# A change to a kernel

A Trainium2 kernel in raw Bass. Each change is traced through the code before it is run; then its result is given, and at the end why.

## The inputs

From the reference program:

~~~python
D_MODEL = 1024
BATCH = 1
SEQ = 256
DEPTH = 1
N_HEADS_A = 8
HEAD_DIM = 64
WIDTH_A = N_HEADS_A * HEAD_DIM
IDX_HEADS = 8
IDX_DIM = 64
TOPK_MAX = 256
N_HEADS_B = 8
WIDTH_B = N_HEADS_B * HEAD_DIM
N_BUCKETS = 32
MAX_DISTANCE = 128
PEER_HEADS = 8
N_KEYS = 128
N_EXPERTS = N_KEYS * N_KEYS
PEER_QDIM = 256
PEER_HALF = PEER_QDIM // 2
PEER_TOPK = 16
Q_BLOCK = 128
TOK_CHUNK = 128
EPS = 1e-6
IN_SPLIT_SIZES = (WIDTH_A, WIDTH_A, WIDTH_A,
                  IDX_HEADS * IDX_DIM, IDX_DIM, IDX_HEADS,
                  WIDTH_B, WIDTH_B, WIDTH_B,
                  D_MODEL, D_MODEL)
IN_WIDTH = 3 * WIDTH_A + IDX_HEADS * IDX_DIM + IDX_DIM + IDX_HEADS + 3 * WIDTH_B + 2 * D_MODEL
MEM_LEN = 256
CONV_CH = D_MODEL // 4
MOBA_WIDTH = D_MODEL // 2
N_MOBA_HEADS = MOBA_WIDTH // HEAD_DIM
GLA_WIDTH = D_MODEL // 4
N_GLA_HEADS = 4
GLA_DV = GLA_WIDTH // N_GLA_HEADS
GLA_DK = GLA_DV // 2
GLA_KEY_WIDTH = N_GLA_HEADS * GLA_DK
GLA_GATE_RANK = 16
GLA_CHUNK = 64
def setup_inputs(seed=0):
    out = dict(first_inputs(seed))
    for name, value in second_inputs(seed + 1).items():
        if name != "x":
            out[name + "_2"] = value
    return out
def setup_inputs(seed=0):
    import zlib
    import numpy as np
    out = dict(_drawn_inputs(seed))
    spreads = {}
    factors = {'b_ada': 3.869,
     'norm1_g': 3.13,
     'norm2_g': 2.907,
     'sc_conv_b_2': 6.102,
     'gla_b_gate_2': 8.0,
     'gla_norm_g_2': 4.015,
     'norm_xattn_g_2': 8.0,
     'norm_mem_g_2': 7.302,
     'ffn_conv_b_2': 23.552,
     'norm_ffn_g_2': 8.0}
    for name, (base, spread) in spreads.items():
        noise = np.random.default_rng([zlib.crc32(name.encode()), seed]).standard_normal(out[name].shape)
        drawn = base * np.exp(spread * noise) if base else spread * noise
        out[name] = __import__('jax').numpy.asarray(drawn.astype(out[name].dtype))
    for name, factor in factors.items():
        out[name] = (out[name] * factor).astype(out[name].dtype)
    return out
~~~

## The kernel

This version passes the check below. Parts that the changes do not touch are left out, as marked.

~~~python
import math
from contextlib import ExitStack
import numpy as np
import concourse.bass as bass
from concourse import mybir
from concourse.alu_op_type import AluOpType as ALU
ACT = mybir.ActivationFunctionType
F32 = mybir.dt.float32
U32 = mybir.dt.uint32
F32R = mybir.dt.float32r
AX = mybir.AxisListType.X
T = 256
NC = 2048
UNIT = 1024
NEG = -1.0e30
LOW = -3.0e38
GONE = -3.4e38
EPS = 1e-6
class Queues:
    def __init__(self, nc, ctx):
        self.nc = nc
        self.ctx = ctx
        self.names = ["tensor", "vector", "scalar", "gpsimd", "sync"]
        self.items = {n: [] for n in self.names}
        self.sems = {n: ctx.enter_context(nc.semaphore(f"done_{n}")) for n in self.names}
        self.count = {n: 0 for n in self.names}
        self.nload = 0
    def do(self, eng, fn, *after, inc=True, apart=False):
        if eng != "tensor" and not apart:
            after = after + ((eng, self.sems[eng], self.count[eng]),)
        self.items[eng].append((after, fn, self.sems[eng] if inc else None, 1))
        if inc:
            self.count[eng] += 1
        return (eng, self.sems[eng], self.count[eng])
    def load(self, eng, out, in_, *after):
        self.nload += 1
        sem = self.ctx.enter_context(self.nc.semaphore(f"dma{self.nload}"))
        return self.dma(eng, out, in_, sem, 1, *after)
    def dma(self, eng, out, in_, sem, nth, *after):
        e = self.engine(eng)
        self.items[eng].append((after, lambda: e.dma_start(out, in_), sem, 16))
        return (f"dma {id(sem)}", sem, 16 * nth)
    def engine(self, n):
        return {"tensor": self.nc.tensor, "vector": self.nc.vector, "scalar": self.nc.scalar,
                "gpsimd": self.nc.gpsimd, "sync": self.nc.sync}[n]
    def emit(self, eng, handle):
        seen = {}
        for after, fn, sem, by in self.items[eng]:
            for m in after:
                if m is None:
                    continue
                who, s, v = m
                if v > 0 and seen.get(who, 0) < v:
                    handle.wait_ge(s, v)
                    seen[who] = v
            ins = fn()
            if sem is not None:
                ins.then_inc(sem, by)
def build(nc, A, out, scratch):
    with ExitStack() as ctx:
        q = Queues(nc, ctx)
        V, S, G, TE = nc.vector, nc.scalar, nc.gpsimd, nc.tensor
        def sb(name, shape, dt=F32, where=ctx):
            return where.enter_context(nc.sbuf_tensor(name, shape, dt))
# ... lines 65 to 67 left out
        H = sb("H", [128, 2, 8, T], F32R)
# ... lines 69 to 74 left out
        banks = [ctx.enter_context(nc.psum_tensor(f"bank{i}", [128, 512], F32)) for i in range(8)]
# ... lines 76 to 78 left out
        def take():
            assert len(held) < 8
            while bank_at[0] % 8 in held:
                bank_at[0] += 1
            i = bank_at[0] % 8
            bank_at[0] += 1
            held.add(i)
            return i
        def free(b, mark):
            bank_free[b] = mark
            held.discard(b)
        def room(n=1):
            return 8 - len(held) >= n + 2
        ident = cst[:, 0:128]
        ones = cst[:, 128:256]
# ... lines 94 to 97 left out
        def dve(fn, *after, **k):
            return q.do("vector", fn, *after, **k)
        def act(fn, *after, **k):
            return q.do("scalar", fn, *after, **k)
        def pool(fn, *after, **k):
            return q.do("gpsimd", fn, *after, **k)
        def pe(fn, *after, **k):
            return q.do("tensor", fn, *after, **k)
        def mm(o, l, r, start, stop, *after, inc=False):
            return pe(lambda: TE.matmul(o, l, r, start=start, stop=stop, skip_group_check=True), *after, inc=inc)
        def mm3(o, l, r, start, stop, *after, inc=False):
            mm(o, l[0], r[0], start, False, *after)
            mm(o, l[0], r[1], False, False)
            return mm(o, l[1], r[0], False, stop, inc=inc)
        jobs = []
        def spawn(gen):
            jobs.append(gen)
        def pump(conc=3):
            for g in list(jobs[:conc]):
                if next(g, "end") == "end":
                    jobs.remove(g)
        def drain():
            while jobs:
                pump()
        slot_ap, slot_sem, slot_uses, slot_free = [], [], [], []
        sets = {}
        def add_slots(name, aps):
            sets[name] = list(range(len(slot_ap), len(slot_ap) + len(aps)))
            for ap in aps:
                slot_sem.append(ctx.enter_context(nc.semaphore(f"slot{len(slot_ap)}")))
                slot_ap.append(ap)
                slot_uses.append(0)
                slot_free.append(())
# ... lines 131 to 133 left out
        AB = ringb[:, 2:4, :].rearrange("p a b -> p (a b)")
        queue, loaded, ready, turn = [], [], [], {}
        limit = [0]
        ahead = [4]
        share = [0]
        part = {}
        bufs = [(split[:, i, 0, :], split[:, i, 1, :]) for i in range(3)]
        buf_free = [(i, None) for i in range(3)]
        closed = set()
        def add_bufs(t, n, *after):
            for i in range(n):
                buf_free.append((len(bufs), after[0] if after else None))
                bufs.append((t[:, i, 0, :], t[:, i, 1, :]))
        def close_bufs():
            closed.update(range(3, len(bufs)))
            buf_free[:] = [x for x in buf_free if x[0] not in closed]
        def plan(name, n, where, kind="split", width=UNIT):
            for i in range(n):
                j = part.get(name, 0)
                part[name] = j + 1
                queue.append((name, j, width, where, kind))
        def fetch():
            if len(loaded) == limit[0]:
                return False
            name, j, width, where, kind = queue[len(loaded)]
            ss = sets[where]
            s = ss[turn.get(where, 0) % len(ss)]
            if slot_free[s] is None:
                return False
            turn[where] = turn.get(where, 0) + 1
            slot_uses[s] += 1
            w = A[name].shape[2]
            per = max(w // UNIT, 1)
            src = A[name][j // per][:, (j % per) * UNIT:(j % per) * UNIT + width]
            raw = slot_ap[s][:, 0:width]
            m = q.dma("sync", raw, src, slot_sem[s], slot_uses[s], *slot_free[s])
            slot_free[s] = None
            loaded.append((raw, m, s))
            return True
        def prepare():
            name, j, width, where, kind = queue[len(ready)]
            raw, m, s = loaded[len(ready)]
            if kind == "raw":
                ready.append((raw, m, s))
                return
            b, free_at = buf_free.pop(0)
            hi, lo = bufs[b]
            mh = act(lambda: S.copy(hi[:, 0:width], raw), m, free_at, apart=True)
            if share[0] and len(ready) % share[0] == 0:
                ml = pool(lambda: G.tensor_tensor(lo[:, 0:width], raw, hi[:, 0:width].bitcast(F32), ALU.subtract),
                          mh, free_at, apart=True)
            else:
                ml = dve(lambda: V.tensor_tensor(lo[:, 0:width], raw, hi[:, 0:width].bitcast(F32), ALU.subtract),
                         mh, free_at, apart=True)
            slot_free[s] = (ml,)
            ready.append(((hi, lo), ml, b))
        taken = [0]
        def unit(name, conc=3):
            while name != "w_ada" and queue[taken[0]][0] == "w_ada":
                ada_step()
            n = taken[0]
            taken[0] += 1
            assert queue[n][0] == name, (queue[n], name)
            while fetch():
                pass
            while len(ready) < min(len(loaded), n + ahead[0]) and (buf_free or queue[len(ready)][4] == "raw"):
                prepare()
            assert len(ready) > n
            pump(conc)
            data, m, s = ready[n]
            def done(mark):
                if queue[n][4] == "raw":
                    slot_free[s] = (mark,)
                elif s not in closed:
                    buf_free.append((s, mark))
            return data, m, done
        l_vecs = q.load("scalar", vecs[:, :], A["vecs"])
        l_cst = q.load("scalar", cst[:, :], A["cst"])
        l_x = q.load("scalar", xT[:, :, :], A["xT"])
        VO = A["voff"]
        def vec(name, j, n=1):
            o = VO[name] + j
            return vecs[:, o:o + n]
        def tri3(ap, n):
            return ap.rearrange("p (a b) -> p a b", a=n)
        def flat(ap):
            return ap.rearrange("p a b -> p (a b)")
        m_cond = act(lambda: S.activation(cond[:, :], vec("c", 0, 8), ACT.Silu), l_vecs)
        m_mod = []
        ada_at = {"k": 0, "g": 0, "free": [None, None], "sum": None}
        def ada_sum():
            if ada_at["sum"]:
                g, acc, m = ada_at["sum"]
                ada_at["sum"] = None
                b = take()
                for j in range(8):
                    last = mm(banks[b][:, j:j + 1], acc[:, j * 128:(j + 1) * 128], ones[:, 0:1], True, True,
                              m, l_cst, bank_free[b], inc=(j == 7))
                ada_at["free"][g % 2] = last
                m_mod.append(dve(lambda: V.tensor_tensor(mod[:, 8 * g:8 * g + 8], banks[b][:, 0:8], vec("b_ada", 8 * g, 8), ALU.add),
                                 last, l_vecs))
                free(b, m_mod[-1])
# ... lines 236 to 250 left out
        def newton(r, ms, t, m):
            m = dve(lambda: V.tensor_tensor(t, r, r, ALU.mult), m)
            m = dve(lambda: V.tensor_tensor(t, t, ms, ALU.mult), m)
            m = dve(lambda: V.tensor_scalar(t, t, -0.5, 1.5, ALU.mult, ALU.add), m)
            return dve(lambda: V.tensor_tensor(r, r, t, ALU.mult), m)
        t_free = [None] * 3
        def sumsq():
            st = {"b": take(), "k": 0}
            def add(src, m):
                k = st["k"]
                st["k"] += 1
                t = rT[:, 2 + k % 2, :]
                m = act(lambda: S.activation(t, src, ACT.Square), m, t_free[k % 2], apart=True)
                t_free[k % 2] = st["last"] = mm(banks[st["b"]][:, 0:T], ones, t, k == 0, k == 7, m, l_cst,
                                                    bank_free[st["b"]], inc=True)
            st["add"] = add
            return st
        def norm(src, st, gain, m_free=(), shift=None, m_shift=(), dst=None, keep=None):
            assert st["k"] == 8
            b = st["b"]
            ms, r, t0 = rT[:, 0, :], rT[:, 1, :], rT[:, 4, :]
# ... lines 272 to 275 left out
            m = newton(r, ms, t0, m)
            if keep is not None:
                return [dve(lambda j=j: V.scalar_tensor_tensor(out=keep[:, j, :], in0=src[:, j, :], scalar=gain(j), in1=r,
                                                               op0=ALU.mult, op1=ALU.mult), m, l_vecs, apart=True)
                        for j in range(8)]
            outs, scaled = [], {}
            def scale(j):
                t = rT[:, 2 + j % 3, :]
                scaled[j] = dve(lambda: V.scalar_tensor_tensor(out=t, in0=src[:, j, :], scalar=gain(j), in1=r,
                                                               op0=ALU.mult, op1=ALU.mult), m, l_vecs, t_free[j % 3], apart=True)
            scale(0)
            scale(1)
            for j in range(8):
                t, hi, lo = rT[:, 2 + j % 3, :], dst[:, 0, j, :], dst[:, 1, j, :]
                if shift:
                    n = act(lambda hi=hi, t=t, j=j: S.activation(hi, t, ACT.Identity, bias=shift(j)), scaled[j], *m_shift, apart=True)
                else:
                    n = act(lambda hi=hi, t=t: S.copy(hi, t), scaled[j], apart=True)
                if j + 2 < 8:
                    scale(j + 2)
                if shift:
                    n = dve(lambda hi=hi, lo=lo, t=t, j=j: V.scalar_tensor_tensor(
                        out=lo, in0=t, scalar=shift(j), in1=hi.bitcast(F32), op0=ALU.add, op1=ALU.subtract), n, apart=True)
                else:
                    n = dve(lambda hi=hi, lo=lo, t=t: V.tensor_tensor(lo, t, hi.bitcast(F32), ALU.subtract), n, apart=True)
                t_free[j % 3] = n
                outs.append(n)
            return outs
        def cut(hi, lo, src, *after):
            m = act(lambda: S.copy(hi, src), *after)
            return dve(lambda: V.tensor_tensor(lo, src, hi.bitcast(F32), ALU.subtract), m)
        def lin(name, ncols, rhs, m_rhs, evac, kt=8, conc=3, c0=0):
            at = {"left": 0}
            for p in range(c0 // 2, ncols // 2):
                b = None
                for j in range(2):
                    for k in range(kt):
                        if at["left"] == 0:
                            w, lw, done = unit(name, conc)
                            at.update(w=w, lw=lw, done=done, left=8)
                        if b is None:
                            b = take()
                        o = (8 - at["left"]) * 128
                        at["left"] -= 1
                        wh, wl = at["w"]
                        last = mm3(banks[b][:, j * T:(j + 1) * T], (wh[:, o:o + 128], wl[:, o:o + 128]), rhs(k),
                                   k == 0, k == kt - 1, at["lw"], m_rhs(k), bank_free[b],
                                   inc=(k == kt - 1 or at["left"] == 0))
                        if at["left"] == 0:
                            at["done"](last)
                evac(p, b, last)
        def lin_nat(name, lhs, m_lhs, width, evac):
            b2 = None
            kk = UNIT // width
            for c in range(8 // kk):
                w, lw, done = unit(name)
                b2 = b2 or [take(), take()]
                for ki in range(kk):
                    k = c * kk + ki
                    for t in range(2):
                        last = mm3(banks[b2[t]][:, 0:width], lhs(k, t),
                                   (w[0][:, ki * width:(ki + 1) * width], w[1][:, ki * width:(ki + 1) * width]),
                                   k == 0, k == 7, lw, m_lhs(k), bank_free[b2[t]], inc=True)
                done(last)
            for t in range(2):
                evac(t, b2[t], last)
        def of(X):
            return lambda k: (X[:, 0, k, :], X[:, 1, k, :])
        def of_t(X):
            return lambda k, t: (X[:, 0, k, t * 128:(t + 1) * 128], X[:, 1, k, t * 128:(t + 1) * 128])
        hk, hkt = of(H), of_t(H)
        def copy_to(dst, store):
            def evac(c, b, m):
                n = act(lambda: S.copy(dst[:, c * 512:(c + 1) * 512], banks[b][:, :]), m)
                store.append(n)
                free(b, n)
            return evac
        def nat_to(dst, width, store):
            def evac(t, b, m):
                n = act(lambda: S.copy(dst[:, t * width:(t + 1) * width], banks[b][:, 0:width]), m)
                store.append(n)
                free(b, n)
            return evac
        def attend(heads, qT, kT, vN, Y, y0, marks, bm, m_bm, W_of, st_all, scale, sc, m_free, ydone):
# ... lines 360 to 362 left out
            def item(pair, t, par):
                while not state["z"] or (pair not in state["y"] and state["live"]):
                    yield
                z = state["z"].pop(0)
                L, PT = sc[:, z * 512:(z + 1) * 512], sc[:, 1536 + z * 512:1536 + (z + 1) * 512]
                nk = W_of(t)
                W = 128 * nk
                hs = [4 * pair + par, 4 * pair + par + 2]
                rows = slice(64 * par, 64 * par + 64)
                while not room(1 if pair in state["y"] else 3):
                    yield
                if pair not in state["y"]:
                    yb = [take(), take()]
                    state["y"][pair] = [yb, [bank_free[i] for i in yb], 0]
                    state["live"] = 1
                b = take()
                for i, h in enumerate(hs):
                    last = mm(banks[b][:, i * 256:i * 256 + W], qT[rows, h // 2, t * 128:(t + 1) * 128],
                              kT[rows, h // 2, 0:W], True, True, *marks(), bank_free[b], inc=(i == 1))
# ... lines 382 to 384 left out
                if bm:
                    m = dve(lambda: V.scalar_tensor_tensor(out=Lz, in0=bz, scalar=scale, in1=bm(hs[0], t, W),
                                                           op0=ALU.mult, op1=ALU.add), last, *lfree[z], *m_bm(), apart=True)
                    free(b, m)
                    m = dve(lambda: V.tensor_reduce(st[:, 0:2], Lz, AX, ALU.max, negate=True), m)
# ... lines 390 to 394 left out
                for i in range(2):
                    e = act(lambda i=i: S.activation(Lz[:, i, :], src[:, i, :], ACT.Exp, bias=st[:, i:i + 1], scale=esc,
                                                     accum_out=st[:, 4 + i:5 + i]), m, *lfree[z], apart=True)
                if not bm:
                    free(b, e)
                m = dve(lambda: V.reciprocal(st[:, 6:8], st[:, 4:6]), e)
# ... lines 401 to 403 left out
                yield
                while not room(1):
                    yield
                b = take()
# ... lines 408 to 413 left out
                PTz = tri3(PT, 2)
                m = act(lambda b=b: S.copy(PTz[:, :, 0:W], tri3(banks[b][:, :], 2)[:, :, 0:W]), last, *ptfree[z], apart=True)
                free(b, m)
                yield
                yb, fr, _ = state["y"][pair]
                for i, h in enumerate(hs):
                    for k in range(nk):
                        last = mm(banks[yb[i]][64 * par:64 * par + 64, t * 128:(t + 1) * 128],
# ... lines 422 to 434 left out
            def run():
                lanes = []
                left = list(items)
                while left or lanes:
                    if len(lanes) < 3 and left:
                        if not lanes or lanes[-1][1] > 0:
                            lanes.append([item(*left.pop(0)), 0])
                    for ln in list(lanes):
                        ln[1] += 1
                        if next(ln[0], "end") == "end":
                            lanes.remove(ln)
                    yield
            return run()
        def parted(w, where, kind="split", width=UNIT):
            for nm, k in w:
                plan(nm, k, where, kind, width)
        plan("w_ada", 16, "far", "raw")
        parted([("w_qi", 4), ("w_ki", 1), ("w_wi", 1), ("w_qb", 4), ("w_kb", 4), ("w_vb", 4)], "far")
        for nm, k in [("w_qa", 4), ("w_ka", 4), ("w_va", 4), ("w_g", 16), ("w_pb", 4)]:
            for i in range(k):
                plan(nm, 1, "far")
                plan("w_ada", 1, "far", "raw")
        parted([("w_pa", 4), ("w_o", 8)], "far")
        parted([("w_pq", 16), ("u", 128)], "four")
# ... lines 459 to 466 left out
        plan("w_dn", 22, "far2")
        limit[0] = [k[0] for k in queue].index("v") + 2
        ph = ExitStack()
        far = sb("far", [128, 3, UNIT], where=ph)
        add_slots("far", [far[:, i, :] for i in range(3)])
        sets["far"] = sets["four"] + sets["far"]
        PA = sb("PA", [128, 20672], where=ph)
# ... lines 474 to 477 left out
        def scr(n):
            a = off[0]
            off[0] += n
            assert off[0] <= base[0].shape[1], off[0]
            return base[0][:, a:a + n]
        zbuf = sb("zbuf", [128, 2, 3, 384], where=ph)
# ... lines 484 to 504 left out
        h1 = norm(xT, sums, lambda j: sm[:, 24 + j:25 + j], [m_A1], shift=lambda j: mod[:, j:j + 1], m_shift=[m_mod1], dst=H)
        mh = lambda k: h1[k]
        ohs = sc_a[0:32, :]
        l_oh = q.load("scalar", ohs[:, 0:384], A["oh"])
# ... lines 509 to 523 left out
                stores.append(q.load("gpsimd", scratch[h], rb, w))
                yield
            bias_end.append(m)
            for h in range(8):
                fl = scratch[h].rearrange("p n -> (p n)")
                src = fl[127:127 + 128 * 383].rearrange("(p n) -> p n", n=383)
                l_bm.append(q.load("gpsimd", bm[:, h, 128:384], src[:, 0:256], stores[h]))
        spawn(bias_job())
        qi_m = []
        lin("w_qi", 4, hk, mh, copy_to(flat(qiT), qi_m))
        w, lw, done = unit("w_ki")
        b = take()
        for k in range(8):
            last = mm3(banks[b][:, 0:T], (w[0][:, k * 128:(k + 1) * 128], w[1][:, k * 128:(k + 1) * 128]), hk(k),
                       k == 0, k == 7, lw, bank_free[b], inc=(k == 7))
        done(last)
        m_ki = act(lambda b=b: S.copy(kiT, banks[b][:, 0:T]), last)
        free(b, m_ki)
        w, lw, done = unit("w_wi")
        b = take()
        for k in range(8):
            last = mm3(banks[b][:, 0:T], (w[0][:, k * 128:(k + 1) * 128], w[1][:, k * 128:(k + 1) * 128]), hk(k),
                       k == 0, k == 7, lw, bank_free[b], inc=(k == 7))
        done(last)
        wiT = wk
        m = act(lambda b=b: S.copy(wiT, banks[b][:, 0:T]), last)
        free(b, m)
        b = take()
        for t in range(2):
            last = pe(lambda b=b, t=t: TE.transpose(banks[b][:, 128 * t:128 * t + 128], wiT[:, 128 * t:128 * t + 128], ident),
                      m, bank_free[b])
        m_wi = dve(lambda b=b: V.tensor_scalar(tri3(sm[:, 48:64], 2), tri3(banks[b][:, 0:256], 2)[:, :, 0:8], (64 ** -0.5) * (8 ** -0.5), None, ALU.mult), last)
        free(b, m_wi)
        m_bm = []
        def index_job():
            m_rel_free = None
            for t in range(2):
                W = 128 * (t + 1)
                rel = relb.rearrange("p (a b) -> p a b", a=8)[:, :, 0:W]
                for par in range(2):
                    for g in range(2):
                        while not room(1):
                            yield
                        b = take()
                        hs = [par + 4 * g, par + 4 * g + 2]
                        rows = slice(64 * par, 64 * par + 64)
                        for i, h in enumerate(hs):
                            last = mm(banks[b][:, i * 256:i * 256 + W], qiT[rows, h // 2, t * 128:(t + 1) * 128],
                                      kiT[rows, 0:W], True, True, qi_m[-1], m_ki, bank_free[b], inc=(i == 1))
                        mr = act(lambda b=b, h=hs[0], rel=rel, W=W: S.activation(
                            rel[:, h:h + 3:2, :], tri3(banks[b][:, :], 2)[:, :, 0:W], ACT.Relu), last, m_rel_free)
                        free(b, mr)
                yield
                acc = wk[:, 0:W]
                m = dve(lambda rel=rel, acc=acc, t=t: V.tensor_scalar(acc, rel[:, 0, :], sm[:, 48 + 8 * t:49 + 8 * t], None, ALU.mult),
                        mr, m_wi)
                for h in range(1, 8):
                    m = dve(lambda rel=rel, acc=acc, t=t, h=h: V.scalar_tensor_tensor(
                        out=acc, in0=rel[:, h, :], scalar=sm[:, 48 + 8 * t + h:49 + 8 * t + h], in1=acc,
                        op0=ALU.mult, op1=ALU.add), m)
                m_rel_free = m
                m = pool(lambda acc=acc, W=W, t=t: G.affine_select(out=acc, in_=acc, compare_op=ALU.is_ge, fill=LOW, base=128 * t,
                                                                  pattern=[[-1, W]], channel_multiplier=1), m)
                yield
                for r in range(8):
                    m = dve(lambda acc=acc: V.max(sm[:, 64:72], acc), m)
                    m = dve(lambda acc=acc: V.match_replace(acc, sm[:, 64:72], acc, GONE), m)
                    if r % 2:
                        yield
                a, e = (0, 128) if t == 0 else (128, 384)
                md = madd[:, a:e]
                m = dve(lambda acc=acc, md=md: V.tensor_scalar(md, acc, -3.2e38, NEG, ALU.is_gt, ALU.mult), m)
                m_madd = pool(lambda md=md, W=W, t=t: G.affine_select(out=md, in_=md, compare_op=ALU.is_ge, fill=NEG, base=128 * t,
                                                                     pattern=[[-1, W]], channel_multiplier=1), m)
            m0 = pool(lambda: G.tensor_tensor(bm[:, :, 0:128], bm[:, :, 256:384],
                                              madd[:, 0:128].rearrange("p (a b) -> p a b", a=1).broadcast_to((128, 8, 128)), ALU.add),
                      m_madd, *l_bm)
            m_bm.append(pool(lambda: G.tensor_tensor(bm[:, :, 128:384], bm[:, :, 128:384],
                                                     madd[:, 128:384].rearrange("p (a b) -> p a b", a=1).broadcast_to((128, 8, 256)),
                                                     ALU.add), m0))
        spawn(index_job())
        qa_m, ka_m, va_m, qb_m, kb_m, vb_m = [], [], [], [], [], []
        lin("w_qb", 4, hk, mh, copy_to(qbT, qb_m))
        lin("w_kb", 4, hk, mh, copy_to(kbT, kb_m))
        lin_nat("w_vb", hkt, mh, 512, nat_to(vb, 512, vb_m))
        qb3, kb3, vb3 = tri3(qbT, 4), tri3(kbT, 4), tri3(vb, 2)
        yb_done = {}
        zs = [flat(zbuf[:, i, :, :]) for i in range(2)] + [relw[:, 0:1152], relw[:, 1152:2304]]
        zs = [[z[:, i * 384:(i + 1) * 384] for i in range(3)] for z in zs]
        up2 = up_strict.rearrange("p (o i) -> p o i", o=1).broadcast_to((128, 2, 128))
        def diagonals(z):
            return tri3(z, 3)[:, 0:3:2, :]
        def stick_job():
            while not m_bm:
                yield
            done_z = [tuple(m_bm)] * 4
            for wave in range(2):
                while not room(4):
                    yield
                bs = [take() for _ in range(4)]
                ms = [None] * 4
                for i, b in enumerate(bs):
                    h = 4 * wave + i
                    r = slice(64 * (h % 2), 64 * (h % 2) + 64)
                    mm(banks[b][:, 0:256], kb3[r, h // 2, 0:128], qb3[r, h // 2, :], True, True,
                       qb_m[-1], kb_m[-1], bank_free[b])
                    last = mm(banks[b][:, 256:384], kb3[r, h // 2, 128:256], qb3[r, h // 2, 128:256], True, True, inc=True)
                    ms[i] = act(lambda b=b, i=i: S.activation(zs[i][0], banks[b][:, 0:384], ACT.Abs, scale=0.125),
                                last, *done_z[i], apart=True)
                yield
                mins = [dve(lambda b=b, i=i: V.tensor_scalar(zs[i][1], banks[b][:, 0:384], 0.125, 0.0, ALU.mult, ALU.min),
                            ms[i], *done_z[i], apart=True) for i, b in enumerate(bs)]
                ms = [act(lambda i=i: S.activation(zs[i][0], zs[i][0], ACT.Exp, scale=-1.0), ms[i], apart=True) for i in range(4)]
                yield
                ms = [act(lambda i=i: S.activation(zs[i][0], zs[i][0], ACT.Ln, bias=1.0), ms[i], apart=True) for i in range(4)]
                yield
                ms = [dve(lambda i=i: V.tensor_tensor(zs[i][1], zs[i][1], zs[i][0], ALU.subtract), mins[i], ms[i], apart=True)
                      for i in range(4)]
                yield
                for i, b in enumerate(bs):
                    ms[i] = dve(lambda b=b, i=i: V.scalar_tensor_tensor(out=zs[i][2], in0=banks[b][:, 0:384], scalar=-0.125, in1=zs[i][1],
                                                                        op0=ALU.mult, op1=ALU.add), ms[i], *done_z[i], apart=True)
                    free(b, ms[i])
                    ms[i] = pool(lambda i=i: G.tensor_tensor(diagonals(zs[i][2]), diagonals(zs[i][2]), up2, ALU.mult), ms[i], l_cst,
                                 apart=True)
                yield
                yield
                for i in range(4):
                    while not room(1):
                        yield
                    b = take()
# ... lines 655 to 667 left out
                for p in range(2):
                    while not room(1):
                        yield
                    yb = take()
                    fr = bank_free[yb]
                    for i in (2 * p, 2 * p + 1):
# ... lines 674 to 677 left out
                        last = mm(o[:, 128:256], vb3[:, 1, 64 * h:64 * h + 64], z1[:, 256:384], False, True, inc=True)
                        done_z[i] = (last,)
                    j = 2 * wave + p
                    m = cut(Yb[:, 0, j, :], Yb[:, 1, j, :], banks[yb][:, 0:256], last)
# ... lines 682 to 684 left out
        spawn(stick_job())
        lin("w_qa", 4, hk, mh, copy_to(qaT, qa_m))
        lin("w_ka", 4, hk, mh, copy_to(kaT, ka_m))
        lin_nat("w_va", hkt, mh, 512, nat_to(va, 512, va_m))
        def bm_a(h, t, W):
            a = 0 if t == 0 else 128
            return bm[:, h:h + 3:2, a:a + W]
        ya_done = {}
        def attend_a():
            while not m_bm:
                yield
            yield from attend(8, tri3(qaT, 4), tri3(kaT, 4), tri3(va, 2), Ya, 0, lambda: [qa_m[-1], ka_m[-1], va_m[-1]],
                              bm_a, lambda: m_bm, lambda t: t + 1, sm[:, 80:104], 0.125, sc_a, (m_bm[-1], bias_end[0]), ya_done)
        spawn(attend_a())
        sg_m = []
        def gate(c, b, m):
            d = flat(sg[:, 2 * c:2 * c + 2, :])
            sg_m.append(act(lambda: S.activation(d, banks[b][:, :], ACT.Sigmoid), m, *stores))
            free(b, sg_m[-1])
        lin("w_g", 16, hk, mh, gate)
        M = H
        m_mg = [None] * 8
        def merge_b(c, b, m):
            g = flat(sg[:, 8 + 2 * c:8 + 2 * c + 2, :])
            n = dve(lambda: V.tensor_tensor(g, banks[b][:, :], g, ALU.mult), m, sg_m[-1])
            free(b, n)
        def merge_a(c, b, m):
            g = flat(sg[:, 2 * c:2 * c + 2, :])
            gb = flat(sg[:, 8 + 2 * c:8 + 2 * c + 2, :])
            n = dve(lambda: V.tensor_tensor(g, banks[b][:, :], g, ALU.mult), m)
            free(b, n)
            n = dve(lambda: V.tensor_tensor(g, g, gb, ALU.add), n)
            n = cut(flat(M[:, 0, 2 * c:2 * c + 2, :]), flat(M[:, 1, 2 * c:2 * c + 2, :]), g, n)
            m_mg[2 * c] = m_mg[2 * c + 1] = n
        lin("w_pb", 8, of(Yb), lambda k: yb_done[k], merge_b, kt=4)
        drain()
        while queue[taken[0]][0] == "w_ada":
            ada_step()
        close_bufs()
# ... lines 724 to 726 left out
        def resid(col, sums):
            def evac(c, b, m):
                for j in range(2):
                    i = 2 * c + j
                    if col is None:
                        n = dve(lambda i=i, j=j: V.tensor_tensor(xT[:, i, :], banks[b][:, j * T:(j + 1) * T], xT[:, i, :], ALU.add), m)
                    else:
                        n = dve(lambda i=i, j=j: V.scalar_tensor_tensor(out=xT[:, i, :], in0=banks[b][:, j * T:(j + 1) * T],
                                                                        scalar=mod[:, col + i:col + i + 1], in1=xT[:, i, :],
                                                                        op0=ALU.mult, op1=ALU.add), m)
                    marks[i] = n
                free(b, n)
                m_x.append(n)
                def later():
                    yield
                    for i in (2 * c, 2 * c + 1):
                        sums["add"](xT[:, i, :], marks[i])
                spawn(later())
            marks = {}
            return evac
# ... lines 747 to 751 left out
        PR = sb("PR", [128, 128 * 256], where=ph)
# ... lines 753 to 757 left out
        SC = PR[:, o96:o96 + 4096].rearrange("p (t c n) -> p t c n", t=2, c=16)
# ... lines 759 to 775 left out
        def peer_q(c, b, m):
            z = qh[c % 3]
            e = act(lambda: S.copy(z, banks[b][:, :]), m, qh_free[c % 3])
            free(b, e)
            def later():
                yield
                b = take()
                for t in range(2):
                    for j in range(2):
                        last = mm(banks[b][:, (2 * t + j) * 128:(2 * t + j + 1) * 128],
                                  z[:, j * T + t * 128:j * T + (t + 1) * 128],
                                  skt[:, (2 * c + j) * 128:(2 * c + j + 1) * 128], True, True, e, l_sk, bank_free[b], inc=True)
                qh_free[c % 3] = last
                x = act(lambda: S.copy(SC[:, :, 2 * c:2 * c + 2, :], banks[b][:, :].rearrange("p (t j n) -> p t j n", t=2, j=2)), last)
                free(b, x)
                m_s[c] = x
# ... lines 792 to 796 left out
        def lanes(*chains):
            ms = [None] * len(chains)
            for n, step in enumerate(zip(*chains)):
                for i, (fn, *after) in enumerate(step):
                    ms[i] = dve(fn, ms[i], *after, apart=n > 0)
            return ms
# ... lines 803 to 805 left out
                def top(c):
                    s_, a, e = SC[:, t, c, :], slice(0, 8), slice(8, 16)
                    v_, i_ = tv[:, t, c, :], ti_u[:, c, :]
                    return [(lambda: V.max(v_[:, a], s_), m_s[c // 2]),
                            (lambda: V.max_index(i_[:, a], v_[:, a], s_),),
                            (lambda: V.match_replace(s_, v_[:, a], s_, GONE),),
                            (lambda: V.max(v_[:, e], s_),),
                            (lambda: V.max_index(i_[:, e], v_[:, e], s_),)]
# ... lines 814 to 819 left out
                def pairs(h, cand, cv=cv, cp=cp):
                    a0 = tv[:, t, 2 * h, :].rearrange("p (k o) -> p k o", o=1).broadcast_to((128, 16, 16))
                    a1 = tv[:, t, 2 * h + 1, :].rearrange("p (o k) -> p o k", o=1).broadcast_to((128, 16, 16))
                    cs = slice(16 * h, 16 * h + 8)
                    ct = slice(16 * h + 8, 16 * h + 16)
                    return [(lambda: V.tensor_tensor(cand.rearrange("p (a b) -> p a b", a=16), a0, a1, ALU.add),),
                            (lambda: V.max(cv[:, cs], cand),),
                            (lambda: V.max_index(cp[:, cs], cv[:, cs], cand),),
                            (lambda: V.match_replace(cand, cv[:, cs], cand, GONE),),
                            (lambda: V.max(cv[:, ct], cand),),
                            (lambda: V.max_index(cp[:, ct], cv[:, ct], cand),)]
# ... lines 831 to 875 left out
        def pre(c, b, m):
            if c >= 48:
                assert len(rt_m) == 2
            gelu["m"] = act(lambda: S.activation(flat(P3[:, 2 * c:2 * c + 2, :]), banks[b][:, :], ACT.Gelu),
                            m, rt_m[-1] if c >= 48 else None)
            free(b, gelu["m"])
        lin("u", 128, hk, mh2, pre)
        while fetch():
            pass
        drain()
# ... lines 886 to 893 left out
            def per_token(row):
                return rt[:, row, 4 * g:4 * g + 4].rearrange("p (t o) -> p t o", o=1).broadcast_to((128, 4, 128))
# ... lines 896 to 932 left out
        def coef(i):
            hi, lo = cf[i % 8]
            m = act(lambda: S.copy(hi, P3[:, i, :]), m_G, cf_free[i % 8], apart=True)
            cfm[i] = dve(lambda: V.tensor_tensor(lo, P3[:, i, :], hi.bitcast(F32), ALU.subtract), m, apart=True)
# ... lines 937 to 961 left out
        PB = sb("PB", [128, 20480], where=ph2)
# ... lines 963 to 1023 left out
        def bm_m(h, t, W):
            a = 0 if t == 0 else 128
            return bmm[:, h:h + 3:2, a:a + W]
# ... lines 1027 to 1038 left out
        done(last)
        m_lr = act(lambda b=b: S.copy(lrT[0:16, :], banks[b][0:16, 0:T]), last)
        free(b, m_lr)
        def go(c, b, m):
            n = act(lambda: S.activation(goT, banks[b][:, :], ACT.Silu), m)
            free(b, n)
            g_m.append(n)
# ... lines 1046 to 1049 left out
        def gla_job():
            tri64 = gt[:, 1536:1664]
            hmask = gt[:, 1664:1792]
            la = gt[:, 0:256]
            while not room(1):
                yield
            b = take()
# ... lines 1057 to 1063 left out
            m = act(lambda: S.activation(la, la, ACT.Ln, bias=1.0), m)
            n = dve(lambda: V.tensor_scalar(gt[:, 256:512], zg, 0.0, None, ALU.min), mab)
            free(b, n)
            n = dve(lambda: V.tensor_tensor(la, gt[:, 256:512], la, ALU.subtract), n, m)
            n = dve(lambda: V.tensor_scalar(la, la, 1.0 / 16.0, None, ALU.mult), n)
            yield
            while not room(1):
                yield
            b = take()
# ... lines 1073 to 1075 left out
            bT = gt[:, 256:512]
            m = act(lambda b=b: S.copy(bT, banks[b][:, 0:256]), last)
            free(b, m)
            eb, en, kend = gt[:, 512:768], gt[:, 768:1024], gt[:, 1024:1280]
# ... lines 1080 to 1092 left out
            AT = sc_g[:, 0:1024].rearrange("p (h t c) -> p h t c", h=4, t=2)
            m_at = []
            for h in range(4):
                while not room(1):
                    yield
                b = take()
                for t in range(2):
                    last = mm(banks[b][:, t * 128:(t + 1) * 128], en[32 * h:32 * h + 32, t * 128:(t + 1) * 128],
                              eb[32 * h:32 * h + 32, t * 128:(t + 1) * 128], True, True, m_qk, bank_free[b], inc=True)
                m = act(lambda b=b, h=h: S.copy(AT[:, h, :, :], banks[b][:, 0:256].rearrange("p (t c) -> p t c", t=2)), last)
                free(b, m)
                m = pool(lambda h=h: G.affine_select(out=AT[:, h, :, :], in_=AT[:, h, :, :], compare_op=ALU.is_ge, fill=0.0,
# ... lines 1105 to 1108 left out
                m_at.append(m)
            while not room(1):
                yield
            b = take()
# ... lines 1113 to 1115 left out
            keN = gt[:, 1792:2048]
            m_ke = act(lambda b=b: S.copy(keN, banks[b][:, 0:256]), last)
            free(b, m_ke)
            yield
# ... lines 1120 to 1122 left out
            for c in range(3):
                r = slice(64 * (c % 2), 64 * (c % 2) + 64)
                while not room(1):
                    yield
                b = take()
# ... lines 1128 to 1138 left out
            for pr in range(2):
                while not room(1):
                    yield
                b = take()
# ... lines 1143 to 1147 left out
                for c in range(1, 4):
                    last = mm(banks[b][:, c * 64:(c + 1) * 64], St[:, c - 1, pr * 128:(pr + 1) * 128],
                              eb[:, c * 64:(c + 1) * 64], False, True, m_S[c - 1], inc=True)
                m_o = act(lambda b=b, pr=pr: S.copy(oT[:, pr, :], banks[b][:, 0:256]), last)
                free(b, m_o)
            yield
            oF = gt[:, 2048:2560]
            sqg = gt[:, 0:512]
            m = act(lambda: S.activation(sqg, oF, ACT.Square), m_o)
            while not room(1):
                yield
            b = take()
# ... lines 1160 to 1178 left out
        def ch(c, b, m):
            m_u.append(dve(lambda: V.tensor_tensor(uv[:, :, 2:258], tri3(banks[b][:, :], 2), tri3(ccT, 2), ALU.mult), m, m_cc))
            free(b, m_u[-1])
        lin("w2_ch", 2, hk, mh3, ch)
        def cb(c, b, m):
            for j in range(2):
                t_ = ctmp[:, j * 256:(j + 1) * 256]
                n = dve(lambda j=j, t_=t_: V.tensor_scalar(t_, uv[:, j, 2:258], vec("sc_w", 2 * 2 + j), vec("sc_b", j), ALU.mult, ALU.add),
                        m_u[-1], m_z)
                for tap in (1, 0):
                    n = dve(lambda j=j, t_=t_, tap=tap: V.scalar_tensor_tensor(
                        out=t_, in0=uv[:, j, tap:tap + 256], scalar=vec("sc_w", 2 * tap + j), in1=t_,
                        op0=ALU.mult, op1=ALU.add), n)
            n = dve(lambda: V.tensor_tensor(ctmp, banks[b][:, :], ctmp, ALU.mult), n, m)
            free(b, n)
            m_u.append(cut(flat(Ym[:, 0, 0:2, :]), flat(Ym[:, 1, 0:2, :]), ctmp, n))
# ... lines 1195 to 1197 left out
        def m_cat(k):
            return m_conv if k < 2 else gla_m[0] if k >= 6 else mb_done[k - 2]
# ... lines 1200 to 1203 left out
        h4 = norm(xT, sums, lambda j: vec("norm_xattn_g", j), dst=H)
        xqT = ctmp
        x_q = []
        lin("w2_xq", 2, hk, lambda k: h4[k], copy_to(xqT, x_q))
        xo_done = {}
        spawn(attend(4, tri3(xqT, 2), tri3(xkT, 2), tri3(xv, 2), Ym, 0, lambda: [x_q[-1], x_m[-1]],
                     None, lambda: [], lambda t: 2, sm[:, 80:104], 0.125, sc_b, (m_x[-1],), xo_done))
        drain()
        m_x.clear()
        sums = sumsq()
        lin("w2_xo", 8, of(Ym), lambda k: xo_done[k], resid(None, sums), kt=2)
        drain()
        x_end = m_x[-1]
        ph2.close()
        act_t = sb("act_t", [128, 2, 22, T], F32R, where=ph)
        split4 = sb("split4", [128, 4, 2, UNIT], F32R, where=ph)
        add_bufs(split4, 4, x_end)
        ahead[0] = 7
        share[0] = 3
        tmp = sb("ftmp", [128, 4, 768], where=ph)
        h5 = norm(xT, sums, lambda j: vec("norm_ffn_g", j), dst=H)
        m_act = {}
        def ffn(c, b, m):
            a, g, e = (tmp[:, c % 4, i * 256:(i + 1) * 256] for i in range(3))
            fr = m_act[c - 4] if c >= 4 else m_x[-1]
            bank = banks[b]
            parts = [(d, bank[:, j * T:(j + 1) * T], 2 * c + j) for j, d in ((0, a), (1, g))]
            mk = [act(lambda d=d, z=z, i=i: S.activation(d, z, ACT.Identity, bias=vec("f_b", i), scale=vec("f_w", 2 * 44 + i)),
                      m, fr, apart=True) for d, z, i in parts]
            def later():
                yield
                n = [dve(lambda d=d, z=z, i=i: V.scalar_tensor_tensor(out=d[:, 1:256], in0=z[:, 0:255], scalar=vec("f_w", 44 + i),
                                                                      in1=d[:, 1:256], op0=ALU.mult, op1=ALU.add),
                         mk[x], apart=True) for x, (d, z, i) in enumerate(parts)]
                n = [dve(lambda d=d, z=z, i=i: V.scalar_tensor_tensor(out=d[:, 2:256], in0=z[:, 0:254], scalar=vec("f_w", i),
                                                                      in1=d[:, 2:256], op0=ALU.mult, op1=ALU.add),
                         n[x], apart=True) for x, (d, z, i) in enumerate(parts)]
                free(b, n[1])
                ea = act(lambda: S.activation(e, a, ACT.Silu), n[0], fr, apart=True)
                yield
                x = dve(lambda: V.tensor_tensor(e, e, g, ALU.mult), n[1], ea, apart=True)
                hi, lo = act_t[:, 0, c, :], act_t[:, 1, c, :]
                x = act(lambda: S.copy(hi, e), x, apart=True)
                yield
                m_act[c] = dve(lambda: V.tensor_tensor(lo, e, hi.bitcast(F32), ALU.subtract), x, apart=True)
            spawn(later())
        lin("w_up", 44, hk, lambda k: h5[k], ffn, conc=6)
        m_x.clear()
        sums = sumsq()
        pump(6)
        lin("w_dn", 8, of(act_t), lambda k: m_act[k], resid(None, sums), kt=22)
        drain()
        h6 = norm(xT, sums, lambda j: vec("final_norm_g", j), keep=xT)
        done_ = []
        for j in range(8):
            done_.append(q.load("sync", out[:, j, :], xT[:, j, :], h6[j]))
        assert taken[0] == len(queue) == len(ready)
        block = ctx.enter_context(nc.Block())
        @block.sync
        def _(e):
            q.emit("sync", e)
            for _, s_, v_ in done_:
                e.wait_ge(s_, v_)
        @block.tensor
        def _(e):
            q.emit("tensor", e)
        @block.vector
        def _(e):
            q.emit("vector", e)
        @block.scalar
        def _(e):
            q.emit("scalar", e)
        @block.gpsimd
        def _(e):
            q.emit("gpsimd", e)
        ph.close()
def bucket(n):
    me = 16
    nf = np.maximum(n, 1).astype(np.float32)
    large = me + (np.log(nf / np.float32(me)) / np.float32(math.log(128 / me)) * np.float32(16)).astype(np.int32)
    return np.where(n < me, n, np.minimum(large, 31))
def constants():
    p = np.arange(128)
# ... lines 1287 to 1308 left out
def tiles(w, kt, per):
    K, N = w.shape
    a = w.reshape(kt, 128, N // 128, 128).transpose(2, 1, 0, 3).reshape(N // 128 // per, per, 128, kt * 128)
    return np.ascontiguousarray(a.transpose(0, 2, 1, 3).reshape(N // 128 // per, 128, per * kt * 128))
def rows(w, width):
    kk = NC // width
    a = w.reshape(8 // kk, kk, 128, width).transpose(0, 2, 1, 3)
    return np.ascontiguousarray(a.reshape(8 // kk, 128, NC))
def cols(v):
    v = v.reshape(-1)
    return v.reshape(-1, 128).T
def lay_out(i):
    f = {k: np.asarray(v) for k, v in i.items()}
    A = {}
# ... lines 1323 to 1353 left out
    def ag(a):
        x, y = pad(a[:, :2752], 2816).reshape(-1, 22, 1, 128), pad(a[:, 2752:], 2816).reshape(-1, 22, 1, 128)
        return np.concatenate([x, y], 2).reshape(a.shape[0], 5632)
# ... lines 1357 to 1364 left out
    A["b_gate"] = f["gla_b_gate_2"]
    parts = [("c", cols(f["c"])), ("b_ada", cols(f["b_ada"])), ("norm1_g", cols(f["norm1_g"])),
             ("norm2_g", cols(f["norm2_g"])), ("final_g", cols(f["final_g"])), ("norm_mix_g", cols(f["norm_mix_g_2"])),
             ("norm_xattn_g", cols(f["norm_xattn_g_2"])), ("norm_mem_g", cols(f["norm_mem_g_2"])),
# ... lines 1369 to 1372 left out
    voff, n = {}, 0
    for name, a in parts:
        voff[name] = n
        n += a.shape[1]
    A["vecs"] = np.ascontiguousarray(np.concatenate([a for _, a in parts], 1))
    A["cst"], A["oh"], A["gcst"], A["bmm"] = constants()
    return A, voff
def kernel(**inputs):
# ... lines 1381 to 1385 left out
    for name, a in arrays.items():
        A[name] = nc.dram_tensor(f"in_{name}", a.shape, mybir.dt.from_np(a.dtype), kind="ExternalInput").ap()
        feeds[f"in_{name}"] = a
    A["voff"] = voff
    scratch = nc.dram_tensor("skew", (8, 128, 384), F32, kind="Internal").ap()
    out = nc.dram_tensor("out_0", (128, 8, 256), F32, kind="ExternalOutput").ap()
# ... lines 1392 to 1396 left out
~~~

## The check

Each version is built for the chip and then run in the instruction-level simulator with its race detector on. The run must end, and the outputs must be finite and agree with the reference within bounds. A version can fail by a data race, a semaphore race, a deadlock, NaN or inf, wrong values, a read of memory that it has not written, or a refusal by the build. The simulator fills memory that was never written with NaN and refuses most reads of bytes that still belong to an earlier tile.

## Change 1, to the kernel above

~~~diff
--- before.py
+++ after.py
@@ -170,15 +170,25 @@
             slot_free[s] = None
             loaded.append((raw, m, s))
             return True
-        def prepare():
+        copied = []
+        def prepare_hi():
+            name, j, width, where, kind = queue[len(copied)]
+            raw, m, s = loaded[len(copied)]
+            if kind == "raw":
+                copied.append(None)
+                return
+            b, free_at = buf_free.pop(0)
+            hi, lo = bufs[b]
+            mh = act(lambda: S.copy(hi[:, 0:width], raw), m, free_at, apart=True)
+            copied.append((b, mh, free_at))
+        def prepare_lo():
             name, j, width, where, kind = queue[len(ready)]
             raw, m, s = loaded[len(ready)]
             if kind == "raw":
                 ready.append((raw, m, s))
                 return
-            b, free_at = buf_free.pop(0)
+            b, mh, free_at = copied[len(ready)]
             hi, lo = bufs[b]
-            mh = act(lambda: S.copy(hi[:, 0:width], raw), m, free_at, apart=True)
             if share[0] and len(ready) % share[0] == 0:
                 ml = pool(lambda: G.tensor_tensor(lo[:, 0:width], raw, hi[:, 0:width].bitcast(F32), ALU.subtract),
                           mh, free_at, apart=True)
@@ -196,9 +206,12 @@
             assert queue[n][0] == name, (queue[n], name)
             while fetch():
                 pass
-            while len(ready) < min(len(loaded), n + ahead[0]) and (buf_free or queue[len(ready)][4] == "raw"):
-                prepare()
-            assert len(ready) > n
+            while len(ready) < len(copied):
+                prepare_lo()
+            while len(copied) < min(len(loaded), n + ahead[0]) and (buf_free or queue[len(copied)][4] == "raw"):
+                prepare_hi()
+            while len(ready) <= n:
+                prepare_lo()
             pump(conc)
             data, m, s = ready[n]
             def done(mark):
@@ -554,7 +567,7 @@
                       m, bank_free[b])
         m_wi = dve(lambda b=b: V.tensor_scalar(tri3(sm[:, 48:64], 2), tri3(banks[b][:, 0:256], 2)[:, :, 0:8], (64 ** -0.5) * (8 ** -0.5), None, ALU.mult), last)
         free(b, m_wi)
-        m_bm = []
+        m_bm, index_end = [], []
         def index_job():
             m_rel_free = None
             for t in range(2):
@@ -593,6 +606,7 @@
                 a, e = (0, 128) if t == 0 else (128, 384)
                 md = madd[:, a:e]
                 m = dve(lambda acc=acc, md=md: V.tensor_scalar(md, acc, -3.2e38, NEG, ALU.is_gt, ALU.mult), m)
+                index_end.append(m)
                 m_madd = pool(lambda md=md, W=W, t=t: G.affine_select(out=md, in_=md, compare_op=ALU.is_ge, fill=NEG, base=128 * t,
                                                                      pattern=[[-1, W]], channel_multiplier=1), m)
             m0 = pool(lambda: G.tensor_tensor(bm[:, :, 0:128], bm[:, :, 256:384],
@@ -614,9 +628,9 @@
         def diagonals(z):
             return tri3(z, 3)[:, 0:3:2, :]
         def stick_job():
-            while not m_bm:
-                yield
-            done_z = [tuple(m_bm)] * 4
+            while len(index_end) < 2:
+                yield
+            done_z = [tuple(index_end[-1:])] * 4
             for wave in range(2):
                 while not room(4):
                     yield
@@ -1243,6 +1257,7 @@
                 yield
                 x = dve(lambda: V.tensor_tensor(e, e, g, ALU.mult), n[1], ea, apart=True)
                 hi, lo = act_t[:, 0, c, :], act_t[:, 1, c, :]
+                yield
                 x = act(lambda: S.copy(hi, e), x, apart=True)
                 yield
                 m_act[c] = dve(lambda: V.tensor_tensor(lo, e, hi.bitcast(F32), ALU.subtract), x, apart=True)
@@ -1250,6 +1265,7 @@
         lin("w_up", 44, hk, lambda k: h5[k], ffn, conc=6)
         m_x.clear()
         sums = sumsq()
+        pump(6)
         pump(6)
         lin("w_dn", 8, of(act_t), lambda k: m_act[k], resid(None, sums), kt=22)
         drain()
~~~

### Trace

1. Hunks in diff order.
- `prepare` becomes `prepare_hi` (pops a buffer, ScalarE copy to `hi`, appends to `copied`) and `prepare_lo` (VectorE or GpSimd subtract to `lo`, sets `slot_free[s]`, appends to `ready`).
- `unit` emits the pending `lo` halves, then new `hi` halves, then `lo` until `ready` exceeds n.
- `m_bm, index_end = [], []`; `index_job` appends the mark of its `md` write, once per t.
- `stick_job` gates on two `index_end` entries, and `done_z` starts from that VectorE mark instead of the GpSimd mark in `m_bm`. It touches `zbuf` and `relw`.
- The ffn `later` gets one more yield before the `hi` copy into `act_t`.
- One more `pump(6)` before `w_dn`.

2. Does the split keep each unit's data together? `prepare_hi` indexes `queue` and `loaded` by `len(copied)`; `prepare_lo` indexes by `len(ready)` and takes `b, mh, free_at = copied[len(ready)]`. Raw units append `None` in one list and return from the raw branch in the other before that unpacking, so the indices stay aligned. Each lambda closes over the locals of its own call. Operands and engines are those of the old function.

3. Are the buffers still ordered? `hi` is written by ScalarE after the slot's DMA mark and `free_at`. `lo` is written after `mh` and `free_at`, reading `raw` and `hi`. The matmul waits on `ml`, whose engine waited on `mh`. The next DMA into the slot waits on `slot_free[s] = (ml,)`, and between the halves `slot_free[s]` is `None`, so `fetch` returns False. Thus `raw` cannot be overwritten before the delayed subtract. Buffer b left `buf_free` at the pop and returns only in `done`. Closed.

4. Can `unit` run out of entries? Suppose at unit n that `len(loaded) == n`. Previous calls left `ready` at least n, so every loaded split unit has its `lo` and its slot free; raw slots come back through `done`. `fetch` then succeeds within the limit, as before. If `len(loaded) > n`, nothing more is needed there. For `copied`: when it equals n, every earlier unit was consumed, and `lin` and `lin_nat` call `done` before the next `unit`, so the three permanent buffers are available. First trip: `w_ada` is raw, `copied` gets `None` entries, and `prepare_lo` appends n. In the "four" phase with three buffers, `copied` stays at most n+3; pending slots may delay a fetch, but the next call frees them. `ada_step` is partly left out, so whether it defers its `done` is not visible.

5. Could the new emission order deadlock? Every wait uses a mark that `q.do` or `q.dma` already returned, so it names an instruction appended earlier. The append order satisfies all queues at once. No cycle can form, and each semaphore still has one producer stream.

6. Does a delayed `lo` cross a memory phase? At `close_bufs` up to four units sit ahead; the next ones are the `w_pa` and `w_o` units (4+8), taken before `PR` is allocated. The consuming matmuls would cross any boundary later than the `lo`, and the horizon n+`ahead` is unchanged. By the last "u" unit the loop `while len(ready) <= n` has emitted every u subtract, so the slots under `AB` have their marks. `split4` buffers carry `x_end` as `free_at`, applied to both halves. Closed on the printed lines.

7. Is `index_end[-1]` late enough for `relw`? The views are `relw[:, 0:1152]` and `relw[:, 1152:2304]`. The declarations of `relb` and `wk` are left out; 8*256 + 256 = 2304 suggests both lie inside `relw`. Readers of `rel` are the VectorE accumulation for h = 0..7. `acc` is then masked by GpSimd, passed through eight max/match_replace rounds, and read last by `tensor_scalar(md, acc, ...)`. Each waits for its predecessor, and `index_end.append(m)` takes the mark of that last reader. The following GpSimd instructions touch `madd` and `bm`, not `acc`. ScalarE Abs waits on this VectorE count, so old Relu writes, GpSimd writes and VectorE reads are all behind it.

8. Did the old wait on `m_bm` guard anything else? It also implied that the `l_bm` loads and the stores from `rb` had ended. `rb` is in left-out lines, but `gate` carries `*stores` for writing `sg`, which points to `rb` lying there. `zbuf` is its own allocation. `attend_a` keeps explicit `m_bm()` for `bm` and `(m_bm[-1], bias_end[0])` for `sc_a`, so it does not borrow the wait from `stick_job`. Printed stick lines never read `bm` or `madd`. Whether a left-out line of `bias_job` uses `zbuf` cannot be seen.

9. Does the gate change emission time? After the second `index_end.append` no yield comes before `m_bm.append`, so both conditions become true in the same generator step. `index_end[-1:]` is then the t = 1 mark, in a one-element tuple. Bank occupancy by the jobs is unchanged. Closed.

10. ffn job length. Calls to `next` needed: #1 first yield, #2 taps and Silu, #3 product, #4 `hi` copy, #5 `m_act[c]`. It was four. `w_up` gives 16 tiles per pair p, so two units and two pumps per evac. Evac c needs `m_act[c-4]`: job c-4 has had 8 pumps and at most three jobs are alive under conc 6. First such trip c = 4 and last c = 21 both hold.

11. Is `m_act[21]` set when `w_dn` asks for it? After evac 21 the jobs have progress 19:4, 20:2, 21:0. First `pump(6)`: 19 ends, 20:3, 21:1. Second: 20:4, 21:2. `w_dn` with kt=22 calls `unit` at k = 0, 8, 16. At k = 0: 20 ends, 21:3. At k = 8: 21:4. At k = 16: 21:5, so `m_act[21]` exists before k = 21. The total is 2+3 = 5, exactly what is needed; the old 1+3 = 4 matched four. No KeyError.

12. Does the longer job endanger `tmp` or banks? `free(b, n[1])` stays in call #2. The `hi` copy waits on the product mark, `lo` waits on the copy, and reuse of `tmp[:, c % 4]` waits on `m_act[c-4]`, the last reader of `e`. `act_t[:, :, c, :]` is read only after `m_act[c]`. Closed.

13. Weighing. No printed line gives a fault. The riskiest new access is ScalarE writing `zs[2]` and `zs[3]` over the index job's memory without the GpSimd wait; it is closed by `index_end.append(m)` on the last reader of `acc`. The tight pump count closes at five. Left-out `bias_job` and `ada_step` lines leave some doubt. The forecast is that this version should pass.

Verdict before the run: it passes the check (chance of passing: 86 in 100).

### Result

The version failed with a data race.

~~~text
PsumBankConflict: PSUM bank conflict (core 0): DVE READ(bank4) and the earlier Activation READ(bank4) both use PSUM bank 4, partitions 0-31, and nothing orders them: the earlier instruction is Activation instruction #1167 and engine DVE is only synchronized with Activation instructions through #1166.
Prior Instruction I-17306 : ACT Activation out=[dt.float32@ftmp_set+1792:[[3072, 128], [1, 256]]] in=[dt.float32@bank4_set+256:[[512, 128], [1, 256]], dt.float32@vecs_set+266:[[305, 128], [1, 1]], dt.float32@vecs_set+222:[[305, 128], [1, 1]], 0] func=ActivationFunctionType.Identity  update:S[done_scalar]++1
Current Instruction I-14442 : DVE TensorScalarPtr wait:S[done_scalar]>=1155 out=[dt.float32@ftmp_set+1537:[[3072, 128], [1, 255]]] in=[dt.float32@bank4_set:[[512, 128], [1, 255]], dt.float32@vecs_set+177:[[305, 128], [1, 1]], dt.float32@ftmp_set+1537:[[3072, 128], [1, 255]]] op0=AluOpType.mult reverse0=False op1=AluOpType.add reverse1=False apply_transpose=False is_tensor_scalar_addr=False is_scalar_tensor_tensor=True is_tensor_tensor_scan=False negate_second_output=False  update:S[done_vector]++1
~~~

## Trying a fix

The prior instruction, Activation #1167, is the ffn `Identity` that reads the second half of bank4 into `g`. The current one is the first DVE tap, reading the first half into `a`. It waits only on `mk[0]`, count 1155, which reaches #1166; `mk[1]` follows. Formerly, with job c at call #2, job c-1 had just emitted its `lo` subtract, waiting on a `hi` copy issued after `mk[1]`. The added `yield` before that `hi` copy removes this cover. The `prepare_lo` of a unit copied after the evac can still supply it, but not when `share` sends that subtract to GpSimd. A repair can order the first taps behind both bank reads. Waiting on `mk[1]` covers both and keeps the new pipeline. Other printed banks read by both engines already have explicit waits.

~~~diff
--- before.py
+++ after.py
@@ -1249,5 +1249,5 @@
                 n = [dve(lambda d=d, z=z, i=i: V.scalar_tensor_tensor(out=d[:, 1:256], in0=z[:, 0:255], scalar=vec("f_w", 44 + i),
                                                                       in1=d[:, 1:256], op0=ALU.mult, op1=ALU.add),
-                         mk[x], apart=True) for x, (d, z, i) in enumerate(parts)]
+                         mk[1], apart=True) for x, (d, z, i) in enumerate(parts)]
                 n = [dve(lambda d=d, z=z, i=i: V.scalar_tensor_tensor(out=d[:, 2:256], in0=z[:, 0:254], scalar=vec("f_w", i),
                                                                       in1=d[:, 2:256], op0=ALU.mult, op1=ALU.add),
~~~

ScalarE's count for `mk[1]` includes `mk[0]`, so both first taps now start after both `Identity` reads of the bank. The later taps follow them, and `n[1]` still frees the bank after every read. The wait names an instruction appended earlier, so it adds no cycle, and no pump or buffer count moves. What remains is another ordering that was incidental and is now lost, in later ffn or `w_dn` code or in left-out lines; the printed dependencies there look explicit. Chance of passing: 91 in 100.

The patched version passed the check.

The run confirms that waiting on `mk[1]` orders both first taps; it was not made on a chip. This cures the fault and keeps every part of the change. It gives up only the overlap of the `a` tap with the second `Identity`, which one bank forbids. That other printed banks all have explicit waits is too strong: `zg` is read after `mab`, whose instruction is left out. No second printed place needs mending.

## Why change 1 failed

The Trainium skill's PSUM page decides the case: two engines may not access one bank in the same quadrant at once, reads included, even at disjoint columns. A chip is at risk too, since such reads raise `PSUM_COLLISION` and mostly return wrong data. Before the change, `prepare` also protected the taps, because its VectorE subtracts waited on ScalarE copies appended in the same `unit` call.

The trace in hindsight. Step 12 went wrong. It asked whether the longer job endangers banks, but checked only that `free(b, n[1])` stayed in call #2. It never paired `mk[x], apart=True` with the other half's ScalarE read. Step 13 repeats the miss: its "No printed line gives a fault" is false, and it looks for the risk in `zs` instead.

Steps 2 and 3 checked each moved subtract against its own buffers. They did not ask which later VectorE instruction had relied on its wait. Steps 10 and 11 counted pumps correctly, but only for when `m_act` exists. The same count, taken at the second pump after evac c, shows job c-1 at its `hi` copy, which puts no wait on VectorE.

Step 6's "up to four" is only a loose bound: if no left-out line has changed `ahead[0]` from 4, at most three units lie beyond the one taken. Its conclusion stands.

To carry over. When a change delays or splits instructions whose waits other instructions inherit through `seen`, check every pair of engines touching one PSUM bank in the same quadrant, whatever the columns, for an explicit wait, or one still emitted earlier on that queue that covers the other engine's access.
